# A change to a kernel

A Trainium2 kernel in raw Bass. Each change is traced through the code before it is run; then its result is given, and at the end why.

## The inputs

From the reference program:

~~~python
D_MODEL = 1024
BATCH = 1
SEQ = 512
DEPTH = 1
POOL_WINDOWS = (2, 4, 8, 16)
POOL_GROUPS = len(POOL_WINDOWS)
POOL_WIDTH = D_MODEL // 2
POOL_GW = POOL_WIDTH // POOL_GROUPS
N_HEADS = 16
HEAD_DIM = 64
N_KV_GROUPS = 2
HPG = N_HEADS // N_KV_GROUPS
NSA_WIDTH = N_HEADS * HEAD_DIM
KV_WIDTH = N_KV_GROUPS * HEAD_DIM
CMP_LEN = 32
CMP_STRIDE = 16
CMP_HIDDEN = 256
SEL_BLOCK = 64
N_SEL = 16
WINDOW = 512
Q_BLOCK = 64
SEL_BONUS = 1e4
NEG_INF = -1e30
ROPE_THETA = 10000.0
D_FF = 4 * D_MODEL
RMS_EPS = 1e-6
IN_SIZES = (POOL_WIDTH, NSA_WIDTH, KV_WIDTH, KV_WIDTH, KV_WIDTH, KV_WIDTH, KV_WIDTH, KV_WIDTH, 3 * N_HEADS, 2 * D_MODEL)
N_IN = sum(IN_SIZES)
IN_SPLITS = tuple(int(v) for v in np.cumsum(IN_SIZES)[:-1])
N_FOX_HEADS = 8
N_SB_HEADS = 8
FOX_WIDTH = N_FOX_HEADS * HEAD_DIM
SB_WIDTH = N_SB_HEADS * HEAD_DIM
N_GROUPS = 4
EXPERTS_PER_GROUP = 4
N_EXPERTS = N_GROUPS * EXPERTS_PER_GROUP
TOP_K_EXPERTS = 2
D_FF_EXPERT = D_MODEL // 2
Q_BLOCK_2 = 128
N_MOD = 6
def setup_inputs(seed=0):
    out = dict(first_inputs(seed))
    for name, value in second_inputs(seed + 1).items():
        if name != "x":
            out[name + "_2"] = value
    return out
def setup_inputs(seed=0):
    import zlib
    import numpy as np
    out = dict(_drawn_inputs(seed))
    spreads = {}
    factors = {'pe_k': 8.0,
     'pe_v': 2.815,
     'ada_b_2': 3.143,
     'norm1_g_2': 8.0,
     'b_forget_2': 8.0,
     'norm2_g_2': 4.841,
     'router_group_b_2': 64.0,
     'router_expert_b_2': 8.0,
     'final_g_2': 7.649}
    for name, (base, spread) in spreads.items():
        noise = np.random.default_rng([zlib.crc32(name.encode()), seed]).standard_normal(out[name].shape)
        drawn = base * np.exp(spread * noise) if base else spread * noise
        out[name] = jnp.asarray(drawn.astype(out[name].dtype))
    for name, factor in factors.items():
        out[name] = (out[name] * factor).astype(out[name].dtype)
    return out
~~~

## The kernel

This version passes the check below. Parts that the changes do not touch are left out, as marked.

~~~python
from contextlib import ExitStack
import numpy as np
import concourse.bass as bass
from concourse import mybir
F32 = mybir.dt.float32
F32R = mybir.dt.float32r
BF16 = mybir.dt.bfloat16
I32 = mybir.dt.int32
U32 = mybir.dt.uint32
ALU = mybir.AluOpType
ACT = mybir.ActivationFunctionType
AX = mybir.AxisListType.X
S = 512
D = 1024
NEG = -1e30
EPS = 1e-6
NRAW = 5
NSPL = 4
NUNIT = 23
CMP = 31
PACK = (0, 512, 1024, 896)
# ... lines 22 to 27 stand in the diff
VG_MIX, VG_MLP, VG_FIN, V_PS, VG1, VG2, V_C, V_BF = 0, 8, 16, 24, 28, 36, 44, 52
class Mark:
    def __init__(self, sem, step=1):
        self.sem, self.step, self.n, self.at, self.counting = sem, step, 0, {}, True
    def up(self, *keys):
        self.n += self.step
        for k in keys:
            self.at[k] = self.n
        return self.sem, self.step
    def __call__(self, key):
        return self.sem, self.at.get(key, self.step) if self.counting else self.at[key]
class Dry:
# ... lines 40 to 42 left out
    scalar_tensor_tensor = tensor_copy = memset = reciprocal = tensor_reduce = reduce_max = nothing
# ... lines 44 to 53 left out
class Psum:
    def __init__(self, aps):
        self.aps, self.bank, self.prev = aps, {}, {}
        self.restart()
    def restart(self):
        self.ring, self.last = {}, [None] * 8
    def take(self, key, banks):
        self.ring[banks] = self.ring.get(banks, 0) + 1
        i = banks[self.ring[banks] % len(banks)]
        self.bank[key], self.prev[key] = i, self.last[i]
        self.last[i] = key
        return self.aps[i]
    def __getitem__(self, key):
        return self.aps[self.bank[key]]
def flat(a):
    return a.rearrange("p a b -> p (a b)")
# ... lines 70 to 117 left out
def build_program(nc, t, ctx):
    def sb(name, shape, dt=F32):
        return ctx.enter_context(nc.sbuf_tensor(name, shape, dt))
# ... lines 121 to 125 left out
    RS = sb("RS", [128, NSPL, 2, 1024], F32R)
    RH = sb("RH", [128, 2, 8, S], F32R)
    RAW = sb("RAW", [128, NRAW, 1024])
    X = sb("X", [128, 8, S])
    M = sb("M", [128, 8, S])
    PB = sb("PB", [128, 2, 1280])
    TB = sb("TB", [128, 3, 1280])
    PC = sb("PC", [128, 4, S])
    TAB = sb("TAB", [128, 2, S])
    VV = sb("VV", [128, 2, S])
    TMP = sb("TMP", [128, 4, S])
    identf = sb("identf", [128, 128])
    rotT = sb("rotT", [128, 128])
    onesf = sb("onesf", [128, 128])
    ntri = sb("ntri", [128, 128])
    nones = sb("nones", [128, 128])
    sltm = sb("sltm", [128, 128])
    identb = sb("identb", [128, 128], BF16)
    maskb = sb("maskb", [128, 128], BF16)
    maskt = sb("maskt", [128, 128], BF16)
    trib = sb("trib", [128, 128], BF16)
    onesb = sb("onesb", [128, 128], BF16)
    vecs = sb("vecs", [128, 64])
    modt = sb("modt", [128, 48])
    gsc = sb("gsc", [128, 32])
    small = sb("small", [128, 64])
    RT = sb("RT", [128, 704])
# ... lines 153 to 159 stand in the diff
    with nc.sbuf_tensor("RA", [128, 2, 8, S], F32R) as RA:
        pass
    RAW2 = sb("RAW2", [128, 8, 1024])
    ps = Psum([ctx.enter_context(nc.psum_tensor(f"ps{i}", [128, 512], F32))[:, :] for i in range(8)])
    P = mark("pe_done")
    HI = mark("act_weights_hi")
    A = mark("act_done")
    LOV = mark("dve_weights_lo")
    V = mark("dve_done")
    LOP = mark("pool_weights_lo")
# ... lines 170 to 176 stand in the diff
    XS = [mark(f"unit_rows_landed{i}", 16) for i in range(2)]
    YS = [mark(f"unit_rows_stored{i}", 16) for i in range(2)]
    XE = [mark(f"extra_rows_landed{i}", 16) for i in range(2)]
    YE = [mark(f"extra_rows_stored{i}", 16) for i in range(2)]
    GAT = [mark(f"token_rows_landed{i}", 16) for i in range(4)]
# ... lines 182 to 184 left out
    IDX = {(name, u): n for n, (name, u, _) in enumerate(plan)}
    raws = [RAW[:, i, :] for i in range(NRAW)] + [RAW2[:, i, :] for i in range(8)]
    raws += [flat(M[:, 2 * j:2 * j + 2, :]) for j in range(4)] + [flat(PC[:, 2:4, :]), TB[:, 2, 0:1024]]
# ... lines 188 to 202 left out
    LOADS, SPLITS = [[] for _ in plan], [[] for _ in plan]
# ... lines 204 to 216 left out
    def freed(key):
        return A(("ev", key)) if ("ev", key) in A.at else V(("ev", key))
    def hi_half(act, n):
# ... lines 220 to 222 left out
        act.activation(RS[:, spl[n], 0, :], raws[slot[n]], ACT.Copy).then_inc(*HI.up(n))
# ... lines 224 to 234 left out
    def splits_pool(pool, n):
        for i in SPLITS[n]:
            if lo_by[i] == "pool":
                lo_half(pool, i, LOP)
# ... lines 239 to 245 stand in the diff
    CTB = TB[:, 2, 384:508]
    MCB = TB[:, 2, 508:636]
    HIDS = [TB[:, 1, 0:256], TB[:, 1, 640:896]]
    HT = TB[:, 1, 256:512].rearrange("p (c n) -> p c n", c=2)
    T0, T1 = TB[:, 1, 512:574], TB[:, 1, 576:638]
    SCQ = [PB[:, 0, 0:512], PB[:, 0, 512:1024]]
    SCW = [PB[:, 1, 0:512], PB[:, 1, 512:1024]]
    gts = GTS.rearrange("p (i h b) -> p i h b", i=4, b=3)
    mcb = MCB.rearrange("p (i n) -> p i n", i=4)
    UU, UA, UB, UC = PB[:, 0, 0:512], PB[:, 0, 512:1024], PB[:, 1, 0:512], PB[:, 1, 512:1024]
    WP, ICT = TB[:, 0, 0:512], TB[:, 1, 0:64]
    CA = small[:, 8:16]
    MROW = PC[:, 0:3, :]
    ZEROS = TB[:, 2, 0:1024]
    ADB = RT[:, 512:560]
    QA = KB = PC
    VA = [VV[:, 0, :], VV[:, 1, :], TAB[:, 0, :], TAB[:, 1, :]]
    FB = [TMP[:, 0, :], TMP[:, 1, :]]
    ABT = TMP[:, :, :].rearrange("p a n -> p (a n)")[:, 0:1280]
    RW, RK, IO = flat(VBK[:, :, :])[:, 0:160], flat(KCZ[:, :, :])[:, 0:64], flat(VBK[:, :, :])[:, 160:288]
    G2, GF, G2B = flat(TAB[:, :, :]), flat(VV[:, :, :]), flat(TMP[:, 2:4, :])
# ... lines 267 to 269 left out
    HROWS = [PB[:, 0, 0:1024], PB[:, 1, 0:1024], TB[:, 0, 0:1024], TB[:, 1, 0:1024]]
    XIN, YOUT = [PB[:, 0, 0:1024], PB[:, 1, 0:1024]], [TB[:, 0, 0:1024], TB[:, 1, 0:1024]]
    XH = [RH[:, :, 0:2, :], RH[:, :, 2:4, :]]
    AH = [RH[:, :, 4, :], RH[:, :, 5, :]]
    GU = [PC[:, 0, :], PC[:, 1, :]]
    OB = [[flat(PC[:, 0:2, :]), flat(PC[:, 2:4, :])], [flat(TMP[:, 0:2, :]), flat(TMP[:, 2:4, :])],
          [PB[:, 0, 0:1024], PB[:, 1, 0:1024]], [TB[:, 0, 0:1024], TB[:, 1, 0:1024]]]
# ... lines 277 to 292 left out
        before = [m.n for m in own]
# ... lines 294 to 302 left out
    def tensor(pe):
        ps.restart()
        def take(key, banks=ALL8):
            b = ps.take(key, banks)
            if ps.prev[key] is not None:
                pe.wait_ge(*freed(ps.prev[key]))
            return b
# ... lines 310 to 357 left out
        def row_sums(key, acc, banks=ALL8):
# ... lines 359 to 362 left out
        def spread(key, j, banks=ALL8):
            b = take(key, banks)
            pe.wait_ge(*V(("dg", key)))
            pe.matmul(b[:, :], onesf[:, :], TMP[:, j, :], start=True, stop=True).then_inc(*P.up(key))
        def second(u):
# ... lines 368 to 370 left out
            if u < 10:
                b = take(("rot", u), RB6)
                pe.wait_ge(*V(("rope1", u)))
                pe.matmul(b[:, :], rotT[:, :], TMP[:, j, :], start=True, stop=True).then_inc(*P.up(("rot", u)))
# ... lines 375 to 402 left out
        def compress_out():
            for kv in range(2):
# ... lines 405 to 410 left out
                if kv == 0:
                    pe.wait_ge(*LD["cw2"](0))
# ... lines 413 to 417 left out
                    pe.matmul(b[:, 0:62], rotT[:, :], T0, start=True, stop=True).then_inc(*P.up(("ckr", 0)))
# ... lines 419 to 443 left out
        for i, u in enumerate(QKV):
            dense("w_qkv", u, RH, 0, 8, (lambda k: V(("h", k))) if i == 0 else None, RB6)
            if i == 1:
                pe.wait_ge(*LD["onesf"](0))
# ... lines 448 to 450 left out
                pe.wait_ge(*LD["identf"](0))
                pe.wait_ge(*LD["rotT"](0))
# ... lines 453 to 464 left out
        def attend(tag, N, head, needs, values, start, odd_bank):
            def meet_values(m, js):
                for j in js:
                    c, w = PACK[j], 512 - 128 * j
                    for q in (m, m + 1):
# ... lines 470 to 477 left out
                        last = pe.matmul(b[r0:r0 + 64, 128 * j:512], va, TB[:, q % 3, c:c + w], start=first,
                                         stop=False, skip_group_check=True)
                if js[-1] == 3:
                    last.then_inc(*P.up((tag + "pv", m), (tag + "pv", m + 1)))
            for n in range(N + 3):
                if n % 2 == 0 and n >= 4:
                    meet_values(n - 4, (2, 3))
                for i in (3, 2, 1, 0):
                    if n < N:
                        q, k = head(n)
                        w = 128 * (i + 1)
                        b = take((tag + "sc", n, i), (i,))
# ... lines 490 to 493 left out
                        pe.matmul(b[:, w - 128:w], identb[:, :], maskb[:, :], start=False, stop=True).then_inc(
# ... lines 495 to 497 left out
                if 1 <= n <= N:
                    m = n - 1
                    for j in (0, 1, 3, 2):
                        bi, o = TPL[j]
                        if o == 0:
                            take((tag + "tp", m, bi), (bi,))
                        for ii in range(j, 4):
                            if j == 0:
                                pe.wait_ge(*V((tag + "pt", m, ii)))
                            last = pe.transpose(ps.aps[bi][:, o + 128 * (ii - j):o + 128 * (ii - j) + 128],
                                                PB[:, m % 2, OFF[ii] + 128 * j:OFF[ii] + 128 * j + 128],
# ... lines 509 to 535 stand in the diff
            pe.matmul(b[:, :], WP[:, 128 * u:128 * u + 128], UC, start=True, stop=True).then_inc(*P.up(("yp", u)))
        for m in range(8):
            if m >= 4:
                dense("w_u", m - 4, RH, 0, 8)
                if m == 4:
# ... lines 541 to 544 left out
            if m % 2 == 1:
                dense("w_nsa", m - 1, RA, 0, 8, (lambda k: V(("ev", ("o", k)))) if m == 1 else None)
                dense("w_nsa", m, RA, 0, 8)
        second_u(3)
        for m in range(8):
            dense("w_ga", m, RH, 0, 8)
            if m % 2 == 1:
                dense("w_pp", m // 2, RA, 0, 4, (lambda k: V(("ya", k))) if m == 1 else None)
        for m in range(8):
            dense("w_out", m, RH, 0, 8, (lambda k: V(("mg", k)) if k % 2 == 0 else G(("mg", k))) if m == 0 else None)
        def ada_unit(u):
# ... lines 556 to 561 left out
            if u % 16 == 0:
                take(("ada", J), (7,))
            pe.wait_ge(*LANDED[slot[n]](n))
            for c in range(2):
                cc = 2 * half + c
                last = pe.matmul(ps["ada", J][32 * cc:32 * cc + 1, :], CA[:, k:k + 1],
                                 raws[slot[n]][:, 512 * c:512 * c + 512], start=(k == 0), stop=(k == 7),
                                 skip_group_check=True)
            last.then_inc(*P.up(("fed", n), ("ada", J)))
        for f in range(4):
# ... lines 572 to 578 left out
            if f == 3:
                b = take("modt", RB)
                pe.wait_ge(*LD["modt"](0))
                pe.transpose(b[:, 0:48], TMP[0:48, 0, 0:128], identf[0:48, 0:48]).then_inc(*P.up("modt"))
# ... lines 583 to 622 left out
        def sb_suffix(m):
            SPt = PB[:, m % 2, :]
            pe.wait_ge(*G(("mk", m)))
            for j in (0, 1, 3, 2):
# ... lines 627 to 629 left out
                pe.matmul(b[:, o:o + w], ntri[:, :], SPt[:, PACK[j]:PACK[j] + w], start=False, stop=False,
                          skip_group_check=True)
# ... lines 632 to 634 left out
                last = pe.matmul(b[:, o:o + 128], identb[:, :], maskt[:, :], start=False, stop=True,
                                 skip_group_check=True)
                if j != 1:
                    last.then_inc(*P.up(("su", m, x)))
        def sb_values(n):
            b = take(("so", n // 2), (6, 7))
            for j in range(4):
                for m in (n - 3, n - 2):
# ... lines 643 to 647 left out
                    last = pe.matmul(b[r0:r0 + 64, 128 * j:512], VA[j][:, 64 * m:64 * m + 64],
                                     TB[:, m % 3, PACK[j]:PACK[j] + 512 - 128 * j], start=(j == 0), stop=False,
                                     skip_group_check=True)
            last.then_inc(*P.up(("so", n // 2), ("sbv", n - 3), ("sbv", n - 2)))
        pe.wait_ge(*LD["ntri"](0))
        pe.wait_ge(*LD["nones"](0))
# ... lines 654 to 694 left out
        for ii in range(4):
            last = pe.matmul(b[:, 64:80], onesb[:, :], MB[:, 16 * ii:16 * ii + 16], start=False, stop=(ii == 3),
                             skip_group_check=True)
# ... lines 698 to 715 left out
        def up(u, name, bi):
            d = XH[u % 2]
            b = take((name, u), (bi,))
            for c in range(4):
                n = IDX[name, (u, c)]
                s = spl[n]
                pe.wait_ge(*HI(n))
                for kk in range(2):
                    k = 2 * c + kk
                    if k in (0, 4) and name == "w_gate":
                        pe.wait_ge(*V(("xh", u, k // 4)))
                    xh, xlo = (d[:, x, k // 4, 128 * (k % 4):128 * (k % 4) + 128] for x in (0, 1))
                    wh, wl = (RS[:, s, x, 512 * kk:512 * kk + 512] for x in (0, 1))
                    pe.matmul(b[:, :], xh, wh, start=(k == 0), stop=False)
                    pe.matmul(b[:, :], xlo, wh, start=False, stop=False)
                    if kk == 0:
                        pe.wait_ge(*lo(n))
                    last = pe.matmul(b[:, :], xh, wl, start=False, stop=(k == 7))
                last.then_inc(*P.up(("fed", n), (name, u)))
# ... lines 735 to 774 left out
    def scalar(act):
        def evict(key, out, func=ACT.Copy, rows=slice(0, 128), cols=slice(0, 512), also=(), **kw):
            act.wait_ge(*P(key))
            act.activation(out, ps[key][rows, cols], func, **kw).then_inc(*A.up(("ev", key), *also))
        def square(tag, k, out, **kw):
            act.activation(out, X[:, k, :], ACT.Square, **kw).then_inc(*A.up((tag, k)))
        def root(key, col, src=None):
            act.wait_ge(*P(key))
            act.activation(NR[:, col:col + 4], ps[key][:, 0:4], ACT.Sqrt, bias=small[:, 0:1], scale=1.0 / D).then_inc(
                *A.up(("ev", key)))
        act.dma_start(vecs[:, :], t["vecs"]).then_inc(*LD["vecs"].up(0))
        act.wait_ge(*LD["vecs"](0))
        for k in range(8):
            if k % 2 == 0:
                act.wait_ge(*XL[k // 2](0))
            act.activation(RH[:, 0, k, :], X[:, k, :], ACT.Copy, scale=GM_VECS(VG_MIX, k)).then_inc(*A.up(("h", k)))
# ... lines 791 to 799 left out
        def cmp_front(Q):
# ... lines 801 to 804 left out
            if Q >= 2:
                act.wait_ge(*P(("cb", Q - 2)))
            evict(("cs", Q), SCQ[Q % 2])
            act.wait_ge(*V(("cmax", Q)))
            act.activation(W, W, ACT.Exp).then_inc(*A.up(("cexp", Q)))
        def cmp_back(Q):
            if Q == 0:
                act.wait_ge(*G("masks"))
# ... lines 813 to 840 left out
        evict(("vt", 13), VV[:, 1, :])
        def attend(tag, N, added, first, done):
            for n in range(N + 3):
                if n % 2 == 0 and n >= 4:
                    done(n - 3)
                if n < N:
                    for i in (3, 2, 1, 0):
                        w = 128 * (i + 1)
                        pd = PB[:, n % 2, OFF[i]:OFF[i] + w]
                        key = (tag + "sc", n, i)
                        act.wait_ge(*V((tag + "mx", n, i)))
                        if added:
                            pass
                        elif i == 3 and n >= 2:
                            act.wait_ge(*P((tag + "tp", n - 2, 6)))
                        elif i == 3 and n == 0:
                            act.wait_ge(*first)
                        mx, sm = stat[:, 0, n % 2, i:i + 1], stat[:, 1, n % 2, i:i + 1]
                        if added:
                            act.activation(pd, pd, ACT.Exp, bias=mx, scale=-1.0, accum_out=sm).then_inc(
                                *A.up((tag + "ex", n, i)))
                        else:
                            act.activation(pd, ps[key][:, 0:w], ACT.Exp, bias=mx, accum_out=sm).then_inc(
                                *A.up((tag + "ex", n, i), ("ev", key)))
                if 1 <= n <= N:
                    m = n - 1
                    if m >= 3:
                        act.wait_ge(*P((tag + "pv", m - 3)))
                    for bi, c, w, js in ((4, 0, 512, (0,)), (5, 512, 512, (1, 3)), (6, 1024, 256, (2,))):
                        key = (tag + "tp", m, bi)
# ... lines 871 to 885 stand in the diff
            act.wait_ge(*V(("ev", (name, m))))
            act.activation(TMP[:, m % 4, :], TMP[:, m % 4, :], ACT.Sigmoid).then_inc(*A.up(("sg", name, m)))
        def scaled_y(u):
            evict(("yp", u), PC[:, u, :], scale=GM_VECS(V_PS, u))
        for m in range(8):
# ... lines 891 to 901 left out
        for u in range(4):
            act.wait_ge(*A(("ev", ("yp", u))))
            act.activation(RA[:, 0, u, :], PC[:, u, :], ACT.Copy).then_inc(*A.up(("yh", u)))
        def merged_hi(k, tag):
            act.wait_ge(*G((tag + "sum", k)))
            act.activation(RH[:, 0, k, :], M[:, k, :], ACT.Copy).then_inc(*A.up((tag, k)))
# ... lines 908 to 918 left out
        for m in range(8):
# ... lines 920 to 924 left out
            else:
                if m >= 3:
                    act.wait_ge(*(V(("sq2", m - 2)) if m - 2 == 7 else G(("sq2", m - 2))))
                elif m == 1:
                    act.wait_ge(*G(("mgsum", 7)))
                square("sq2a", m, TMP[:, m % 2, :])
            act.activation(RA[:, 0, m, :], X[:, m, :], ACT.Copy, scale=GM_VECS(VG_MLP, m)).then_inc(*A.up(("ha", m)))
        act.activation(CA, vecs[:, V_C:V_C + 8], ACT.Sigmoid).then_inc(*A.up("ca"))
# ... lines 933 to 942 left out
        for f in range(4):
            for m in range(8):
# ... lines 945 to 958 left out
                act.activation(RH[:, 0, m, :], TMP[:, 2 + i, :], ACT.Copy).then_inc(*A.up(("fh", 8 * f + m)))
# ... lines 960 to 966 left out
            for m in range(8):
                splits_act(act, IDX["w_ff2", 8 * f + m])
                if f == 3:
# ... lines 970 to 974 left out
                    else:
# ... lines 976 to 980 left out
                        act.wait_ge(*(V(("sq3", 7)) if m == 7 else G(("sq3", m))))
# ... lines 982 to 985 left out
        act.activation(NR[:, 4:8], NR[:, 4:8], ACT.Sqrt, bias=small[:, 0:1], scale=1.0 / D).then_inc(*A.up("n2r"))
        for k in range(8):
            act.wait_ge(*V(("h2w", k)))
            act.activation(RH[:, 0, k, :], TMP[:, k % 4, :], ACT.Identity, bias=modt[:, k:k + 1]).then_inc(
                *A.up(("h2", k)))
        def fin_z(name, u, scale, free):
# ... lines 992 to 994 left out
            act.activation(M[0:64, 2 * u, :], ps[name, u][0:64, :], ACT.Copy, scale=scale).then_inc(*A.up((name, u)))
            act.activation(M[64:128, 2 * u + 1, :], ps[name, u][64:128, :], ACT.Copy, scale=scale).then_inc(
# ... lines 997 to 1006 left out
        act.activation(TMP[0:8, 1, :], TMP[0:8, 1, :], ACT.Exp, scale=-1.0).then_inc(*A.up("fexp"))
        act.wait_ge(*A("fexp"))
        act.activation(TMP[0:8, 1, :], TMP[0:8, 1, :], ACT.Ln, bias=small[0:8, 1:2]).then_inc(*A.up("fln"))
# ... lines 1010 to 1016 left out
        def fox_done(m):
            if m % 2 == 1:
                act.wait_ge(*P(("fpv", m)))
                act.activation(RA[:, 0, m // 2, :], ps["fo", m // 2], ACT.Copy).then_inc(*A.up(("oh2", m // 2)))
# ... lines 1021 to 1028 left out
        def sb_logs(n):
# ... lines 1030 to 1037 left out
            act.activation(ABT, ABT, ACT.Exp, scale=-1.0).then_inc(*A.up(("absexp", n)))
            act.wait_ge(*A(("absexp", n)))
            act.activation(ABT, ABT, ACT.Ln, bias=small[:, 1:2]).then_inc(*A.up(("absln", n)))
        def sb_weights(m):
            if m >= 3:
                act.wait_ge(*P(("sbv", m - 3)))
            for x in (0, 1, 2):
                _, o, w = SEGS[x]
                key = ("su", m, x)
                act.wait_ge(*P(key))
                act.activation(TB[:, m % 3, o:o + w], ps["z", m, x][:, 0:w], ACT.Exp).then_inc(
# ... lines 1049 to 1052 left out
        for n in range(10):
# ... lines 1054 to 1057 left out
            if n >= 3 and n % 2 == 1:
                k = n // 2
                act.wait_ge(*P(("so", k)))
                act.activation(RA[:, 0, 3 + k, :], ps["so", k], ACT.Copy).then_inc(*A.up(("sh", k)))
        def gate(name, m):
# ... lines 1063 to 1065 left out
            elif m >= 4:
                act.wait_ge(*G(("mg2sum", m - 4)))
# ... lines 1068 to 1090 left out
        for m in range(8):
# ... lines 1092 to 1095 left out
            else:
                if m >= 3:
                    act.wait_ge(*G(("sq5", m - 2)))
                elif m == 1:
                    act.wait_ge(*G(("mg2sum", 7)))
# ... lines 1101 to 1107 left out
        for k in range(8):
            act.wait_ge(*V(("htw", k)))
            act.activation(M[:, k, :], M[:, k, :], ACT.Identity, bias=modt[:, 24 + k:25 + k]).then_inc(*A.up(("ht", k)))
# ... lines 1111 to 1114 left out
        act.activation(RG["gx"], RG["gx"], ACT.Exp).then_inc(*A.up("gx"))
        act.wait_ge(*V("ex"))
        act.activation(RG["ex"], RG["ex"], ACT.Exp).then_inc(*A.up("ex"))
# ... lines 1118 to 1124 left out
        def prep(u):
            for hf in range(2):
# ... lines 1127 to 1129 left out
                act.activation(XH[u % 2][:, 0, hf, :], ps["xt", u, hf], ACT.Copy).then_inc(*A.up(("xh", u, hf)))
# ... lines 1131 to 1136 left out
        def experts(u0, u1):
# ... lines 1138 to 1144 left out
            for u in range(u0, u1):
# ... lines 1146 to 1160 left out
                act.activation(AH[u % 2][:, 0, :], ps["at", u], ACT.Copy).then_inc(*A.up(("ah", u)))
# ... lines 1162 to 1166 left out
        def normed(i):
            act.wait_ge(*V(("q3", i)))
            act.activation(OB[i][0], OB[i][0], ACT.Copy, scale=small[:, 16 + i:17 + i]).then_inc(*A.up(("q4", i)))
        for i in range(4):
            act.wait_ge(*V(("y2", i)))
            act.activation(OB[i][1], OB[i][0], ACT.Square, accum_out=small[:, 16 + i:17 + i]).then_inc(*A.up(("q1", i)))
            act.wait_ge(*A(("q1", i)))
            act.activation(small[:, 16 + i:17 + i], small[:, 16 + i:17 + i], ACT.Sqrt, bias=small[:, 0:1],
                           scale=1.0 / D).then_inc(*A.up(("fin", i)))
            if i in (1, 2):
                normed(i - 1)
    def vector(dve):
        def tt(out, a, b, op, *keys):
            dve.tensor_tensor(out, a, b, op).then_inc(*V.up(*keys))
        def after(*keys):
            for k in keys:
                dve.wait_ge(*V(k))
        def row_root(key):
            dve.wait_ge(*A(("ev", key)))
            dve.reciprocal(NR[:, 0:4], NR[:, 0:4]).then_inc(*V.up(("rr", key)))
# ... lines 1187 to 1192 left out
        for k in range(8):
            dve.wait_ge(*A(("h", k)))
            dve.scalar_tensor_tensor(RH[:, 1, k, :], X[:, k, :], GM_VECS(VG_MIX, k), hif(RH[:, 0, k, :]), ALU.mult,
# ... lines 1196 to 1208 left out
        def rope_second(u):
# ... lines 1210 to 1214 left out
            else:
                dve.wait_ge(*G(("ropec", u)))
            dve.wait_ge(*P(("rot", u)))
            tt(TMP[:, j, :], ps["rot", u], TAB[:, 1, :], ALU.mult, ("ev", ("rot", u)))
            after(("ev", ("rot", u)))
            if u < 8:
                tt(X[:, u, :], TMP[:, j, :], TMP[:, 2 + j, :], ALU.add, ("q", u))
                return
# ... lines 1223 to 1229 stand in the diff
            if kv == 0:
                dve.wait_ge(*A(("ev", ("rmsb", 1))))
            else:
                after(("cmp", 0))
            src = ps["w_qkv", u]
            for g in range(2):
                h = slice(64 * g, 64 * g + 64)
# ... lines 1237 to 1239 left out
            if kv == 0:
                dve.wait_ge(*LD["pe2"](0))
            for lp in range(16):
                o = FP[kv][:, lp * 62:lp * 62 + 62].rearrange("p (g n) -> p g n", g=2)
                dve.tensor_scalar(o, F2[:, :, 2 * lp:2 * lp + 481:16], PE2[:, kv * 16 + lp:kv * 16 + lp + 1], None,
                                  ALU.add).then_inc(*V.up(("cmp", kv)))
        def fin(u):
# ... lines 1247 to 1249 left out
            elif v == 14:
# ... lines 1251 to 1257 left out
            elif u < 12:
# ... lines 1259 to 1297 left out
        def cmp_front(Q):
# ... lines 1299 to 1304 left out
            if Q == 0:
                dve.wait_ge(*LD["mcb"](0))
            dve.wait_ge(*P(("ct", Q)))
            for i in range(4):
                tt(W4[:, i], B4[:, i], mcb[:, i, :].unsqueeze(1).broadcast_to([128, 4, 32]), ALU.add, ("ev", ("ct", Q)))
# ... lines 1310 to 1320 left out
            dve.reciprocal(SR, SR).then_inc(*V.up(("c9", Q)))
            after(("c9", Q))
            S4 = SR.rearrange("p (i h) -> p i h", i=4)
            tt(S4, S4, gts[:, :, 4 * Q:4 * Q + 4, 0], ALU.mult, ("c10", Q))
# ... lines 1325 to 1327 left out
        for i, u in enumerate(QKV):
            splits_dve(dve, IDX["w_qkv", u])
            if i == 0:
                for k in range(1, 8):
                    dve.wait_ge(*A(("sqa", k)))
                    if k > 1:
                        after(("sq", k - 1))
                    tt(RST, RST, TMP[:, k % 2, :], ALU.add, ("sq", k))
            elif i == 1:
                row_root(("rms", 1))
# ... lines 1338 to 1345 stand in the diff
            for f in FIN.get(i, ()):
                fin(f)
            if i == 6:
                for c in range(8):
                    splits_dve(dve, IDX["w_c", c])
            elif i == 8:
# ... lines 1352 to 1356 left out
        def attend(tag, N, added, weight, done):
            for n in range(N + 3):
                if n % 2 == 0 and n >= 4:
                    done(n - 3)
                if n >= N:
                    continue
                mx, sm, rc = (stat[:, x, n % 2, :] for x in range(3))
                for i in (3, 2, 1, 0):
                    w = 128 * (i + 1)
                    key = (tag + "sc", n, i)
                    dve.wait_ge(*P(key))
                    if added is None:
                        dve.tensor_reduce(mx[:, i:i + 1], ps[key][:, 0:w], AX, ALU.max, negate=True).then_inc(
                            *V.up((tag + "mx", n, i)))
                        continue
                    if i == 3:
                        dve.wait_ge(*added[1](n))
                        if n >= 2:
                            dve.wait_ge(*P((tag + "tp", n - 2, 6)))
                    dve.tensor_tensor_reduce(out=PB[:, n % 2, OFF[i]:OFF[i] + w], in0=ps[key][:, 0:w],
                                             in1=added[0](n)[:, 0:w], scale=-1.0, scalar=3e38, op0=ALU.add,
                                             op1=ALU.min, accum_out=mx[:, i:i + 1]).then_inc(
                        *V.up(("ev", key), (tag + "mx", n, i)))
                dve.wait_ge(*A((tag + "ex", n, 0)))
                dve.reciprocal(rc, sm).then_inc(*V.up((tag + "rc", n)))
                after((tag + "rc", n))
                if weight is not None:
                    tt(rc, rc, weight(n), ALU.mult, (tag + "wt", n))
                    after((tag + "wt", n))
                for i in range(4):
                    w = 128 * (i + 1)
                    pd = PB[:, n % 2, OFF[i]:OFF[i] + w]
                    dve.tensor_scalar(pd, pd, rc[:, i:i + 1], None, ALU.mult).then_inc(*V.up((tag + "pt", n, i)))
# ... lines 1390 to 1399 stand in the diff
                dve.wait_ge(*P(("vt", 13)))
            elif name == "w_ga" and m >= 4:
                dve.wait_ge(*G(("mgsum", m - 4)))
            elif name == "w_ga":
                after(("mga", m + 4))
            elif m >= 4:
                after(("mga", m - 4))
            tt(TMP[:, m % 4, :], ps[name, m], RST, ALU.mult, ("ev", (name, m)))
        def merge_first(key, gate, m, tag):
            dve.wait_ge(*A(("sg", gate, m)))
            dve.wait_ge(*P(key))
            tt(M[:, m, :], TMP[:, m % 4, :], ps[key], ALU.mult, ("ev", key), (tag + "a", m))
# ... lines 1412 to 1415 left out
        def pooled(u):
# ... lines 1417 to 1423 left out
            while sh < w:
                dst = (UA, UB)[k % 2]
                dve.tensor_copy(dst[:, 0:sh], src[:, 0:sh]).then_inc(*V.up(("us", u, sh)))
                tt(dst[:, sh:], src[:, sh:], src[:, 0:512 - sh], ALU.add, ("us", u, sh))
# ... lines 1428 to 1483 left out
        dve.memset(ZEROS, 0.0).then_inc(*V.up("zeros"))
# ... lines 1485 to 1493 left out
        for f in range(4):
            for m in range(8):
# ... lines 1496 to 1505 left out
                if x >= 2:
                    dve.wait_ge(*(G(("ft", x - 2)) if i else A(("fh", x - 2))))
# ... lines 1508 to 1525 left out
            for m in range(8):
# ... lines 1527 to 1536 left out
                if f == 0 and m == 1:
                    for h in range(2):
                        dve.memset(M[:, 4 * h:4 * h + 4, :], 0.0).then_inc(*V.up("kz2"))
# ... lines 1540 to 1546 left out
        dve.reciprocal(NR[:, 4:8], NR[:, 4:8]).then_inc(*V.up("n2b"))
# ... lines 1548 to 1580 left out
        dve.tensor_tensor_scan(TMP[0:8, 3, :], TMP[0:8, 2, :], TMP[0:8, 0, :], 0.0, ALU.add, ALU.add).then_inc(
# ... lines 1582 to 1591 left out
                dve.tensor_copy(VA[i], ps[name, i]).then_inc(*V.up(("ev", (name, i))))
# ... lines 1593 to 1601 left out
        def sb_softplus(n):
# ... lines 1603 to 1605 left out
            for x, o, w in SEGS:
                dve.scalar_tensor_tensor(PB[:, n % 2, o:o + w], ps["z", n, x][:, 0:w], 0.0, ABT[:, o:o + w], ALU.max,
                                         ALU.add).then_inc(*V.up(("sps", n)))
# ... lines 1609 to 1631 left out
        for m in range(8):
            splits_dve(dve, IDX["w2_out", m])
            dve.wait_ge(*P(("w2_out", m)))
            dve.scalar_tensor_tensor(X[:, m, :], ps["w2_out", m], modt[:, 16 + m:17 + m], X[:, m, :], ALU.mult,
                                     ALU.add).then_inc(*V.up(("ev", ("w2_out", m))))
# ... lines 1637 to 1644 left out
        for k in range(8):
            if k == 0:
                dve.wait_ge(*P(("rmsb", 5)))
            elif k == 7:
                dve.wait_ge(*G(("mg2", 7)))
# ... lines 1650 to 1681 left out
        def rinv(a):
            step()
            dve.reciprocal(a, a).then_inc(*chain())
# ... lines 1685 to 1719 left out
        dve.tensor_tensor_scan(xi, xe, xa, 0.0, ALU.add, ALU.add).then_inc(*chain())
# ... lines 1721 to 1799 left out
        def normed(i):
            ss = small[:, 16 + i:17 + i]
            dve.wait_ge(*A(("fin", i)))
            dve.reciprocal(ss, ss).then_inc(*V.up(("q3", i)))
# ... lines 1804 to 1810 left out
        for i in range(4):
            A_, B_ = OB[i]
            dve.wait_ge(*GAT[i](1))
            for hf in range(2):
                h = slice(512 * hf, 512 * hf + 512)
                dve.wait_ge(*P(("xr", i, hf)))
                dve.scalar_tensor_tensor(A_[:, h], A_[:, h], WK[:, 0, i:i + 1], ps["xr", i, hf], ALU.mult,
                                         ALU.add).then_inc(*V.up(("y1", i)))
            after(("y1", i))
            dve.scalar_tensor_tensor(A_, B_, WK[:, 1, i:i + 1], A_, ALU.mult, ALU.add).then_inc(*V.up(("y2", i)))
# ... lines 1821 to 1823 left out
    def gpsimd(pool):
        def tt(out, a, b, op, *keys):
            pool.tensor_tensor(out, a, b, op).then_inc(*G.up(*keys))
        for dst, src, ld in ((identb[:, :], identf[:, :], "identf"), (maskb[:, :], PC[:, 2, 0:128], "maskb"),
                             (maskt[:, :], PC[:, 2, 128:256], "maskt"), (trib[:, :], sltm[:, :], "sltm"),
                             (onesb[:, :], onesf[:, :], "onesf")):
            pool.wait_ge(*LD[ld](0))
            pool.tensor_copy(dst, src).then_inc(*G.up("masks"))
        lo_half(pool, 1, LOP)
        def fin(u):
            v = pend[0]
            if v is not None and v < 8:
                if v == 0:
                    pool.wait_ge(*LD["tab"](0))
                elif v >= 2:
# ... lines 1839 to 1843 left out
        for i, u in enumerate(QKV):
            splits_pool(pool, IDX["w_qkv", u])
            for f in FIN.get(i, ()):
                fin(f)
            if i == 6:
# ... lines 1849 to 1854 stand in the diff
        def merged_lo(k, tag):
            if k % 2:
                pool.wait_ge(*A((tag, k)))
                tt(RH[:, 1, k, :], M[:, k, :], hif(RH[:, 0, k, :]), ALU.subtract, (tag, k))
        def add_square(tag, k):
            if 1 <= k < 7:
                pool.wait_ge(*A((tag + "a", k)))
                if k > 1:
                    pool.wait_ge(*G((tag, k - 1)))
                tt(RST, RST, TMP[:, k % 2, :], ALU.add, (tag, k))
# ... lines 1865 to 1903 left out
        def inside(n):
            pool.wait_ge(*V(("sps", n)))
            if n == 0:
                pool.wait_ge(*LD["sltm"](0))
# ... lines 1908 to 1963 left out
    def sync(sp):
# ... lines 1965 to 1970 left out
        def load(n):
            name, u, _ = plan[n]
            r, before = slot[n], raw_prev[n]
            if before is None and r >= NRAW:
                if r < NRAW + 8:
                    sp.wait_ge(*P(("w2_sb", 7)))
                elif r < NRAW + 12:
# ... lines 1978 to 1981 left out
            elif before is not None and plan[before][2] == "raw":
                sp.wait_ge(*P(("fed", before)))
            elif before is not None:
# ... lines 1985 to 1987 left out
            elif n >= moe0:
# ... lines 1989 to 1999 left out
        for i in range(4):
            sp.dma_start(X[:, 2 * i:2 * i + 2, :], t["xT"][:, 2 * i:2 * i + 2, :]).then_inc(*XL[i].up(0))
            if i < 2:
                load(i)
        for name, dst in (("onesf", onesf), ("identf", identf), ("rotT", rotT)):
# ... lines 2005 to 2011 stand in the diff
        for n in range(first_ff):
            loads(plan[n][:2])
        zeroed = 0
        for n in range(first_ff, first_sb):
            loads(plan[n][:2])
            if plan[n][0] == "w_ff1" and zeroed < 2 * NUNIT - 16:
                if zeroed == 0:
                    sp.wait_ge(*V("zeros"))
# ... lines 2020 to 2044 left out
        for i in range(4):
            if i < 2:
                sp.wait_ge(*G(("q5", i)))
# ... lines 2048 to 2055 left out
    for body, _ in engines:
# ... lines 2057 to 2065 left out
def tiles(w, pad=0):
    w = np.asarray(w)
    if pad:
        w = np.concatenate([w, np.zeros((w.shape[0], pad), w.dtype)], axis=1)
    K, N = w.shape[0] // 128, w.shape[1] // 128
# ... lines 2071 to 2077 left out
def cols(v, n):
    return np.asarray(v).reshape(n, 128).T
def constants():
    f = np.float32
    c = {}
    c["identf"] = np.eye(128, dtype=f)
    r = np.zeros((128, 128), f)
# ... lines 2085 to 2089 left out
                r[64 * b + d - 32, 64 * b + d] = 1
    c["rotT"] = r
    c["onesf"] = np.ones((128, 128), f)
    i, j = np.arange(128)[:, None], np.arange(128)[None, :]
    c["ntri"] = -(i >= j).astype(f)
# ... lines 2095 to 2100 stand in the diff
        ang = (pos.astype(f)[:, None] * inv[None, :]).astype(f)
        ang = np.concatenate([ang, ang], axis=-1)
        return np.cos(ang).T.astype(f), np.sin(ang).T.astype(f)
    co, si = table(np.arange(S))
    c["tab"] = np.stack([np.concatenate([co, co]), np.concatenate([si, si])], axis=1)
    co, si = table(np.arange(CMP) * 16 + 31)
    c["ctb"] = np.concatenate([np.tile(co, (2, 2)), np.tile(si, (2, 2))], axis=1)
    tt_ = np.arange(S).reshape(4, 128).T[:, :, None]
    n = np.arange(32)[None, None, :]
    c["mcb"] = np.where((16 * n + 31 > tt_) | (n == 31), NEG, 0.0).astype(f).reshape(128, 128)
    c["ict"] = np.tile(np.concatenate([1.0 / np.minimum(np.arange(16) + 1, w) for w in (2, 4, 8, 16)]).astype(f), (128, 1))
    rk = np.zeros((128, 64), f)
# ... lines 2113 to 2118 left out
def layout(i):
# ... lines 2120 to 2122 left out
    u, q, kc, vc, ks, vs, kw, vw, g, gm = np.split(w, np.cumsum([512, 1024, 128, 128, 128, 128, 128, 128, 48]), axis=1)
    a["w_qkv"] = tiles(np.concatenate([q, ks, kw, kc, vc, vs, vw, g], axis=1), pad=80)
    ck = [np.asarray(i[n])[0].reshape(4, 4, 128, 256).transpose(0, 2, 1, 3).reshape(4, 128, 1024)
          for n in ("w_ck1", "w_cv1")]
    a["w_c"] = np.concatenate(ck)
    c2 = np.asarray(i["w_ck2"])[0].reshape(2, 128, 64).transpose(1, 0, 2)
    v2 = np.asarray(i["w_cv2"])[0].reshape(2, 128, 64).transpose(1, 0, 2)
    a["cw2"] = np.concatenate([c2, c2, v2], axis=2)
    a["pe2"] = np.concatenate([np.asarray(i[n])[0].reshape(16, 128).T for n in ("pe_k", "pe_v")], axis=1)
# ... lines 2132 to 2185 left out
~~~

## The check

Each version is built for the chip and then run in the instruction-level simulator with its race detector on. The run must end, and the outputs must be finite and agree with the reference within bounds. A version can fail by a data race, a semaphore race, a deadlock, NaN or inf, wrong values, a read of memory that it has not written, or a refusal by the build. The simulator fills memory that was never written with NaN and refuses most reads of bytes that still belong to an earlier tile. The race detector takes semaphore waits and drains, with what follows from them, as order. Queue order serves between TensorE's matmuls and transposes, except in the row-tile case below; on another engine it does not order a compute instruction's write after an earlier compute instruction's read, whatever the distance. It also counts as data races, when nothing orders them, two engines on one PSUM bank and 32-partition quadrant, reads included; two matmuls from different row tiles of one tiling mode into one bank and quadrant; and two Pool instructions in which different Q7 cores both read or both write the same 16 partitions, the cores being counted from each operand's start partition. A wait on an engine's compute instruction covers its earlier compute instructions. Most reads of SBUF or PSUM bytes last written under another tensor's name are refused, padding included.

## Change 1, to the kernel above

~~~diff
--- before.py
+++ after.py
@@ -22,6 +22,8 @@
 OFF = (0, 128, 384, 768)
 TPL = ((4, 0), (5, 0), (6, 0), (5, 384))
 SEGS = ((0, 0, 512), (1, 512, 512), (2, 1024, 256))
+NBK = {3: (0, 0), 2: (1, 0), 0: (1, 384), 1: (2, 0)}
+TPX = ((0, 0), (1, 0), (2, 0), (1, 384))
 SBP = ((0, 0), (1, 0), (2, 0), (1, 384))
 QKV = (10, 11, 14, 0, 1, 2, 3, 4, 5, 6, 7, 8, 9, 12, 13)
 ALL8 = (0, 1, 2, 3, 4, 5, 6, 7)
@@ -153,7 +155,7 @@
     PE2 = sb("PE2", [128, 32])
     KCZ = sb("KCZ", [128, 4, 32])
     VBK = sb("VBK", [128, 4, 128])
-    stat = sb("stat", [128, 3, 2, 4])
+    stat = sb("stat", [128, 3, 4, 4])
     MB = sb("MB", [128, 80], BF16)
     POS = sb("POS", [128, 8], U32)
     EXI = sb("EXI", [1, 8], I32)
@@ -170,7 +172,7 @@
     G = mark("pool_done")
     XL = [mark(f"x_landed{i}", 16) for i in range(4)]
     LD = {n: mark(f"landed_{n}", 16) for n in (
-        "vecs", "onesf", "identf", "rotT", "tab", "ntri", "nones", "sltm", "maskb", "maskt", "pe2", "mcb", "cw2",
+        "vecs", "onesf", "identf", "rotT", "tab", "ntri", "nones", "sltm", "maskb", "maskz", "maskt", "pe2", "mcb", "cw2",
         "ctb", "wp", "ict", "mod", "modt", "adab", "nf", "fb0", "fb1", "rw", "rk", "io", "g2r", "g2b", "gfb")}
     ZERO = mark("slots_zeroed", 16)
     SCAT = mark("rows_scattered", 16)
@@ -239,7 +241,9 @@
     RST, GTS = RT[:, 0:512], RT[:, 512:704]
     NR = small[:, 32:56]
     SQ2 = PB[:, 0, 0:512]
-    Kz = M[:, :, :].rearrange("p (b g r) n -> p b g r n", b=2, g=2)
+    Kd = M[:, 0:4, :].rearrange("p (b g) n -> p b g n", b=2)
+    MZ = M[:, 7, :]
+    PN = [[PB[:, 0, :], PB[:, 1, :]], [TB[:, 2, :], flat(M[:, 4:7, :])[:, 0:1280]]]
     F2 = PB[:, 0, 0:1024].rearrange("p (g n) -> p g n", g=2)
     FP = (PB[:, 1, 0:992], TB[:, 0, 0:992])
     CW2 = TB[:, 2, 0:384].rearrange("p (c n) -> p c n", c=2)
@@ -509,27 +513,61 @@
                                                 identf[:, :])
                         if j != 1:
                             last.then_inc(*P.up((tag + "tp", m, bi)))
-        def nsa_start(m):
-            if m % 4 == 0:
-                pr = m // 4
+        def nsa_scores(s):
+            pr, br = s // 2, s % 2
+            if s == 0:
+                pe.wait_ge(*V(("q", 0)))
+            if s < 2:
+                pe.wait_ge(*V(("k", 8 + br)))
+            for i in (3, 2, 0, 1):
+                x, o = NBK[i]
+                w = 128 * (i + 1)
+                for a in range(2):
+                    b = ps["ns", s, a, x] if o else take(("ns", s, a, x), (0, 1, 2, 3, 4, 5, 6))
+                    h = slice(64 * a, 64 * a + 64)
+                    pe.matmul(b[:, o:o + w], X[h, pr, 128 * i:128 * i + 128], Kd[h, br, pr // 4, 0:w], start=True,
+                              stop=True).then_inc(*P.up(("nsc", s, a, i)))
+        def nsa_turn(s):
+            for a in range(2):
+                pe.wait_ge(*G(("npt", s, a)))
+                for j in (0, 1, 3, 2):
+                    x, o = TPX[j]
+                    b = ps["ntp", s, a, x] if o else take(("ntp", s, a, x), (0, 1, 2, 3, 4, 5, 6))
+                    for ii in range(j, 4):
+                        c = OFF[ii] + 128 * j
+                        last = pe.transpose(b[:, o + 128 * (ii - j):o + 128 * (ii - j) + 128],
+                                            PN[s % 2][a][:, c:c + 128], identf[:, :])
+                    if j != 1:
+                        last.then_inc(*P.up(("ntp", s, a, x)))
+        def nsa_values(s):
+            pr, br = s // 2, s % 2
+            if br == 0:
                 b = take(("o", pr), (7,))
-                pe.wait_ge(*V("vbk"))
-                pe.wait_ge(*A(("ev", ("cb", pr // 2))))
+                if pr == 0:
+                    pe.wait_ge(*V("vbk"))
+                    pe.wait_ge(*A(("ev", ("cb", 3))))
                 pe.matmul(b[:, :], VBK[:, 2 * (pr // 4) + pr % 2, :], PC[:, pr // 2, :], start=True, stop=False,
                           skip_group_check=True)
-            return False
-        def nsa_needs(n):
-            br, g = (n // 2) % 2, n // 16
-            if n == 0:
-                return [V(("q", 0)), V(("k", 8)), G("masks")]
-            return [V(("k", 9))] if n == 2 else []
-        def nsa_values(q, j):
-            br = (q // 2) % 2
-            if j == 0 and q in (0, 2):
+            if s < 2:
                 pe.wait_ge(*A(("ev", ("vt", 12 + br))))
-            return VV[:, br, 128 * j + 64 * (q // 16):128 * j + 64 * (q // 16) + 64]
-        attend("n", 32, lambda n: (X[:, n // 4, :], Kz[:, (n // 2) % 2, n // 16, n % 2, :]), nsa_needs, nsa_values,
-               nsa_start, lambda m: ("o", m // 4))
+            b = ps["o", pr]
+            for j in range(4):
+                x, _ = TPX[j]
+                for a in range(2):
+                    if j < 3:
+                        pe.wait_ge(*freed(("ntp", s, a, x)))
+                    last = pe.matmul(b[64 * a:64 * a + 64, 128 * j:512],
+                                     VV[:, br, 128 * j + 64 * (pr // 4):128 * j + 64 * (pr // 4) + 64],
+                                     TB[:, a, PACK[j]:PACK[j] + 512 - 128 * j], start=False, stop=False,
+                                     skip_group_check=True)
+            last.then_inc(*P.up(("npv", s)))
+        for n in range(18):
+            if n < 16:
+                nsa_scores(n)
+            if n >= 2:
+                nsa_values(n - 2)
+            if 1 <= n <= 16:
+                nsa_turn(n - 1)
         def second_u(u):
             b = take(("yp", u))
             pe.wait_ge(*V(("uc", u)))
@@ -871,15 +909,23 @@
                         act.wait_ge(*P(key))
                         act.activation(TB[:, m % 3, c:c + w], ps.aps[bi][:, 0:w], ACT.Copy).then_inc(
                             *A.up(("ev", key), *[(tag + "T", m, j) for j in js]))
-        def nsa_done(m):
-            if m % 4 == 3:
-                act.wait_ge(*P(("npv", m)))
-                act.activation(RA[:, 0, m // 4, :], ps["o", m // 4], ACT.Copy).then_inc(*A.up(("oh", m // 4)))
-        attend("n", 32, False, P(("cb", 3)), nsa_done)
-        act.wait_ge(*P(("ntp", 31, 6)))
+        for n in range(18):
+            for a in range(2 if n < 16 else 0):
+                for i in (3, 2, 0, 1):
+                    pd = PN[n % 2][a][:, OFF[i]:OFF[i] + 128 * (i + 1)]
+                    mx, sm = (stat[:, x, 2 * (n % 2) + a, i:i + 1] for x in (0, 1))
+                    act.wait_ge(*V(("nmx", n, a, i)))
+                    act.activation(pd, pd, ACT.Exp, bias=mx, scale=-1.0, accum_out=sm).then_inc(*A.up(("nex", n, a, i)))
+            for a in range(2 if 1 <= n <= 16 else 0):
+                evict(("ntp", n - 1, a, 2), TB[:, a, 1024:1280], cols=slice(0, 256))
+            if n >= 3 and n % 2 == 1:
+                k = n // 2 - 1
+                act.wait_ge(*P(("npv", n - 2)))
+                act.activation(RA[:, 0, k, :], ps["o", k], ACT.Copy).then_inc(*A.up(("oh", k)))
+        act.wait_ge(*P(("nsc", 15, 1, 1)))
         for i in range(4):
             act.dma_start(X[:, 2 * i:2 * i + 2, :], t["xT"][:, 2 * i:2 * i + 2, :]).then_inc(*XL[i].up(1))
-        act.wait_ge(*P(("npv", 31)))
+        act.wait_ge(*P(("npv", 15)))
         act.dma_start(WP, t["w_pool"]).then_inc(*LD["wp"].up(0))
         act.dma_start(ICT, t["ict"]).then_inc(*LD["ict"].up(0))
         def sigmoid(name, m):
@@ -1223,7 +1269,7 @@
             for g in range(2):
                 for p in range(2):
                     h = slice(64 * g, 64 * g + 64)
-                    tt(Kz[64 * p:64 * p + 64, u - 8, g, p, :], TMP[h, j, :], TMP[h, 2 + j, :], ALU.add, ("k", u))
+                    tt(Kd[64 * p:64 * p + 64, u - 8, g, :], TMP[h, j, :], TMP[h, 2 + j, :], ALU.add, ("k", u))
         def blocks(u):
             kv = u - 10
             dve.wait_ge(*P(("w_qkv", u)))
@@ -1338,8 +1384,6 @@
                 dve.wait_ge(*LD["identf"](0))
                 after(("rr", ("rms", 1)))
                 diagonal(("rmsb", 1), 0, 3)
-                for h in range(2):
-                    dve.memset(M[:, 4 * h:4 * h + 4, :], 0.0).then_inc(*V.up("kzero"))
                 dve.memset(PB[:, 1, :], 0.0).then_inc(*V.up("scz"))
                 dve.memset(TB[:, 1, 0:1024], 0.0).then_inc(*V.up("scz2"))
                 dve.wait_ge(*LD["tab"](0))
@@ -1390,10 +1434,47 @@
         def out_lo(key, k, hi):
             dve.wait_ge(*hi)
             tt(RA[:, 1, k, :], ps[key], hif(RA[:, 0, k, :]), ALU.subtract, ("ev", key))
-        def nsa_done(m):
-            if m % 4 == 3:
-                out_lo(("o", m // 4), m // 4, A(("oh", m // 4)))
-        attend("n", 32, None, lambda n: gts[:, :, 2 * (n // 4) + n % 2, 1 + (n // 2) % 2], nsa_done)
+        def nsa_shift(n):
+            if n == 0:
+                dve.wait_ge(*LD["maskz"](0))
+                dve.wait_ge(*P(("cb", 3)))
+            elif n >= 2:
+                dve.wait_ge(*P(("ntp", n - 2, 1, 2)))
+            for i in (3, 2, 0, 1):
+                x, o = NBK[i]
+                w = 128 * (i + 1)
+                for a in range(2):
+                    dve.wait_ge(*P(("nsc", n, a, 0 if i == 2 else i)))
+                    dve.tensor_tensor_reduce(out=PN[n % 2][a][:, OFF[i]:OFF[i] + w], in0=ps["ns", n, a, x][:, o:o + w],
+                                             in1=MZ[:, 512 - w:512], scale=-1.0, scalar=3e38, op0=ALU.add, op1=ALU.min,
+                                             accum_out=stat[:, 0, 2 * (n % 2) + a, i:i + 1]).then_inc(
+                        *V.up(("nmx", n, a, i), ("ev", ("ns", n, a, x))))
+        def nsa_weight(n, a):
+            pr, br = n // 2, n % 2
+            sm, rc = (stat[:, x, 2 * (n % 2) + a, :] for x in (1, 2))
+            dve.wait_ge(*A(("nex", n, a, 1)))
+            dve.reciprocal(rc, sm).then_inc(*V.up(("nrc", n, a)))
+            after(("nrc", n, a))
+            tt(rc, rc, gts[:, :, 2 * pr + a, 1 + br], ALU.mult, ("nwt", n, a))
+        def nsa_out(n, a, x):
+            key = ("ntp", n, a, x)
+            dve.wait_ge(*P(key))
+            dve.tensor_copy(TB[:, a, 512 * x:512 * x + 512], ps[key]).then_inc(*V.up(("ev", key)))
+        for n in range(18):
+            if n < 16:
+                nsa_shift(n)
+                nsa_weight(n, 0)
+            if 1 <= n <= 16:
+                nsa_out(n - 1, 0, 0)
+                nsa_out(n - 1, 0, 1)
+                nsa_out(n - 1, 1, 0)
+            if n < 16:
+                nsa_weight(n, 1)
+            if 1 <= n <= 16:
+                nsa_out(n - 1, 1, 1)
+            if n >= 3 and n % 2 == 1:
+                k = n // 2 - 1
+                out_lo(("o", k), k, A(("oh", k)))
         def scaled_gate(name, m):
             dve.wait_ge(*P((name, m)))
             if name == "w_gb" and m == 0:
@@ -1849,6 +1930,13 @@
                 for c in range(8):
                     splits_pool(pool, IDX["w_c", c])
         fin(None)
+        for n in range(16):
+            for a in range(2):
+                pool.wait_ge(*V(("nwt", n, a)))
+                for i in (3, 2, 0, 1):
+                    pd = PN[n % 2][a][:, OFF[i]:OFF[i] + 128 * (i + 1)]
+                    pool.tensor_scalar(pd, pd, stat[:, 2, 2 * (n % 2) + a, i:i + 1], None, ALU.mult).then_inc(
+                        *G.up(("npt", n, a)))
         def merged_sum(name, gate, m, tag):
             pool.wait_ge(*V((tag + "b", m)))
             tt(M[:, m, :], M[:, m, :], TMP[:, m % 4, :], ALU.add, (tag + "sum", m))
@@ -2005,7 +2093,7 @@
             const(name, dst[:, :])
         const("tab", TAB[:, :, :])
         for name, dst in (("ntri", ntri[:, :]), ("nones", nones[:, :]), ("sltm", sltm[:, :]),
-                          ("maskb", PC[:, 2, 0:128]), ("maskt", PC[:, 2, 128:256]), ("pe2", PE2[:, :]), ("mcb", MCB),
+                          ("maskb", PC[:, 2, 0:128]), ("maskz", MZ), ("maskt", PC[:, 2, 128:256]), ("pe2", PE2[:, :]), ("mcb", MCB),
                           ("cw2", CW2), ("ctb", CTB)):
             const(name, dst)
         first_ff, first_sb = IDX["w_ff1", 0], IDX["w2_qb", 0]
@@ -2095,6 +2183,7 @@
     c["nones"] = -np.ones((128, 128), f)
     c["sltm"] = (i < j).astype(f)
     c["maskb"] = np.where(j > i, NEG, 0.0).astype(f)
+    c["maskz"] = np.concatenate([np.zeros((128, 384), f), c["maskb"]], axis=1)
     c["maskt"] = np.where(i >= j, NEG, 0.0).astype(f)
     inv = np.power(f(10000.0), -np.arange(0, 64, 2, dtype=f) / f(64)).astype(f)
     def table(pos):
~~~

### Trace

1. Hunks in order.
- Constants `NBK`, `TPX`: tile to (bank index, column offset).
- `stat` grows to [128, 3, 4, 4].
- New semaphore `LD["maskz"]`.
- `Kz` replaced by `Kd` = M[:, 0:4]; `MZ` = M[:, 7]; `PN` = PB[:,0], PB[:,1], TB[:,2], M[:, 4:7] first 1280 columns.
- PE: `nsa_scores`, `nsa_turn`, `nsa_values` replace `attend("n")`; ring banks 0..6, bank 7 for `("o", pr)`; scores use K=64 at partitions 0 and 64.
- ACT: Exp in place on `PN`, evict of `("ntp", ., a, 2)` into TB[:, a, 1024:1280]; new waits before the X, WP, ICT loads.
- DVE rope writes `Kd`; the `kzero` memsets go.
- DVE: `nsa_shift`, `nsa_weight`, `nsa_out`.
- Pool: `tensor_scalar` on `PN` with `stat[:, 2]`.
- SP loads `maskz`; constant [128, 512].

2. Coverage and legality. `Kd[64p:64p+64, u-8, g]` is written for both p, g and u = 8, 9, so M[:, 0:4] is fully written without the memset. `MZ` comes by DMA, waited at n == 0. All buffers keep their tensor names. Pool touches SBUF only. `nsa_shift` has one PSUM input. Score operands `X[h]` and `Kd[h]` start on the same partition. Head 2pr+a lies in group pr//4, matching `Kd[h, br, pr // 4]`. `MZ[:, 512-w:512]` puts the triangle on the last 128 columns. The growth of `stat` is 48 bytes per partition.

3. Ring order on PE. The bank is count mod 7, the count incremented first.
- n=0 scores: (3,a0) 1, (3,a1) 2, (2,a0) 3, (2,a1) 4, i=0 reuses 3 and 4 at column 384, (1,a0) 5, (1,a1) 6.
- n=1 scores: counts 7..12, banks 0,1,2,3,4,5. turn(0): counts 13..18, banks 6,0,1 (a0), 2,3,4 (a1).
- n=2 scores: counts 19..24, banks 5,6,0,1,2,3. values(0). turn(1): 25..30.
Each take waits on the key six or seven takes back: the previous owner lies exactly seven takes earlier.

4. Row tiles in one bank? The Trainium skill, page PSUM, states that different row tiles may not write one bank together. a=0 and a=1 always take separate banks, and i=0 shares the bank of i=2 with the same a. A reused bank is ordered by `freed(prev)`, which follows the earlier matmuls through the DVE or ACT wait on P. In values both a have K=128 and differ only in output partitions. Closed.

5. PE write against DVE read in bank x=1. For i=2 DVE waits `("nsc", n, a, 0)`, the later write into that bank. `("ev", ("ns", n, a, 1))` is set twice and keeps the later count, the i=0 read. No overlap remains.

6. Deadlock at the middle trips? PE scores(2): count 19 waits ns(1,a1,x2), given by shift(1). Counts 20, 21, 22 wait ntp(0,a0,x0..2): DVE `nsa_out(0,0,0)`, `(0,0,1)` in iteration 1 and the ACT evict in iteration 1. Counts 23, 24 wait ntp(0,a1,x0), (0,a1,x1); the last comes after `nsa_weight(1,1)`, which needs ACT exps of n=1, which need shift(1). All of these need only scores(1) and turn(0). turn(0) needs Pool npt(0,a) from weight(0,a), and takes 13..15 wait ns(0,a1,x2), ns(1,a0,x0), ns(1,a1,x0); 16..18 also shift(1). shift(1) needs only scores(1), whose takes 8..12 wait on shift(0). turn(1) count 25 waits ntp(0,a1,x2) from ACT iteration 1; 26.. wait shift(2), which waits `("ntp", 0, 1, 2)`, done. At n=16 turn(15) waits ns(15) keys and ntp(14,1,2). No cycle.

7. TB[:, a] rewrite against values reads. PE order: scores(n), values(n-2), turn(n-1). `nsa_out(n-1)` and the ACT evict wait P ntp(n-1), a later PE count than values(n-2). values waits `freed` for x=0,1,2; j=3 (PACK 896) lies in the x=1 copy, columns 512..1023. Ordered.

8. PN rewrite. shift(n) waits `("ntp", n-2, 1, 2)`, the last transpose of turn(n-2), which followed Pool's npt. For n=0 it waits `("cb", 3)`, covering PE reads of PB. For n=1 it writes TB[:,2] over CW2, CTB, MCB: CW2 is read by PE before nsc; MCB was read by DVE itself in `cmp_front`, followed by `after(("c9", Q))` on a later DVE instruction. The CTB readers are left out. M[:, 4:7] has no earlier writer here.

9. `stat` reuse, slot 2(n%2)+a.
- mx: DVE write at n, ACT read at n-2, DVE waited nex(n-2,a,1), the last exp. Closed.
- sm: ACT write at n after nmx(n); DVE's reciprocal read at n-2 completed through `after(nrc)` before. Closed.
- rc: DVE write at n after Pool read at n-2, through ntp(n-2) and npt. `tt(rc, rc, ...)` follows `after(nrc)`. Closed.

10. Removed block's other effects. The old needs held `G("masks")` for `identb`/`maskb`, not used by the new scores. The `kzero` memsets were on M only. `A(("ev", ("cb", 3)))` covers cb 0..2.

11. X reload. ACT waits `("nsc", 15, 1, 1)`, the last PE read of X. WP and ICT wait npv 15. Bank 7: take waits `("ev", ("o", pr-1))` from `out_lo`, which waits ACT's `oh`, so ACT and DVE do not overlap there. PE take of o(1) at n=4 needs out_lo(0) in DVE iteration 3, reachable.

12. Pool neighbours. The check counts two Pool instructions, when nothing orders them, in which different cores both read or both write the same 16 partitions, cores counted from each operand's start partition. Every new operand starts at partition 0 with 128 partitions, so core k keeps its partitions; the Trainium skill, page GPSIMD Engine Reference, gives that mapping. The four scalings write disjoint columns and only read `stat`. Pool at n+2 rewrites PN after nwt(n+2), which follows shift's wait chain. No conflict.

13. ACT neighbours. The evicts write TB[:, a, 1024:1280] after P ntp. ACT reads bank x=2 while DVE reads x=0, 1: different banks. First writes into TB[:,0] (FP[1]) and TB[:,1] (HIDS, HT, T0) follow ntp(0), hence npt, nwt and all DVE work before shift(0) completed through `after(nrc)`. ACT's earlier accesses precede nex, covered too.

14. After attention. `merge_first` writes M[:, m] on DVE: M[:, 0:4] PE readers precede the P key waited; M[:, 4:7] last read by turn(15), likewise earlier; M[:, 7] read by DVE shift(15), completed through `after(("nrc", 15, 0))`. `pooled` writes PB (UA, UB) and UU/UC writers are left out; PE's last PB read is turn(14) and DVE waited ntp(15). The first ALL8 takes after attention each wait the last owner of their bank, all with ev keys.

15. Values. shift stores -(s+mask) and min = -max; Exp with scale -1 and bias -max gives exp(s+mask-max). Masked entries give 1e30 negated, exp 0, finite. Accumulation in bank 7 starts with the full VBK matmul; transposes with first flags stay in banks 0..6. A `start=True` at column 384 clears bits only, not the i=2 data.

16. Weighing. No printed line shows a race, cycle or wrong index. The riskiest new access is the shared score bank at column 384, closed by `P(("nsc", n, a, 0 if i == 2 else i))`; next is the TB[:,2] overwrite at n=1, whose earlier readers are partly left out. The forecast is a pass.

Verdict before the run: it passes the check (chance of passing: 66 in 100).

### Result

The version passed the check. It also gave the right result on a Trainium2 chip.

## Why change 1 passed

A near version failed with a data race:

~~~text
PsumBankConflict: PSUM bank conflict (core 0): DVE READ(ps3) and the earlier PE WRITE(ps3) both use PSUM bank 3, partitions 0-31, and nothing orders them: the earlier instruction is PE instruction #483 and engine DVE is only synchronized with PE instructions through #481.
Prior Instruction I-1975 :  PE Matmult out=[dt.float32@ps3_set+384:[[512, 128], [1, 128]]] in=[dt.float32@M_set:[[4096, 64], [1, 128]], dt.float32@X_set:[[4096, 64], [1, 128]]] start_tensor_calc=True stop_tensor_calc=True tile_size=(64, 128) tile_position=(0, 0)  update:S[pe_done]++1
[cut]
~~~

From that version to this one:

~~~diff
--- before.py
+++ after.py
@@ -1445,5 +1445,5 @@
                 w = 128 * (i + 1)
                 for a in range(2):
-                    dve.wait_ge(*P(("nsc", n, a, i)))
+                    dve.wait_ge(*P(("nsc", n, a, 0 if i == 2 else i)))
                     dve.tensor_tensor_reduce(out=PN[n % 2][a][:, OFF[i]:OFF[i] + w], in0=ps["ns", n, a, x][:, o:o + w],
                                              in1=MZ[:, 512 - w:512], scale=-1.0, scalar=3e38, op0=ALU.add, op1=ALU.min,
~~~

The tightest place is the shared score bank. `NBK` gives tile 2 `(1, 0)` and tile 0 `(1, 384)`: one bank, columns 0..383 and 384..511. PE issues tiles in the order `(3, 2, 0, 1)`, so tile 0 is written after tile 2. The DVE read of tile 2 in `nsa_shift` must wait for both writes, and `P(("nsc", n, a, 0 if i == 2 else i))` does that.

The rule comes from the Trainium skill, page PSUM: two engines may not use one bank and 32-partition quadrant at once, even on disjoint columns. The message applies the same rule.

The near version waited on `("nsc", n, a, i)`. At n=0 the ring gives tile 2 of a=0 bank 3. The message names a PE write at `ps3_set+384`, 128 columns, `tile_size=(64, 128)` at (0, 0): tile 0 of a=0. DVE was synchronized through #481, PE wrote at #483. With one matmul for (2, a=1) between them, #481 fits the tile 2 matmul of a=0. The message cuts off the DVE instruction. Of the two DVE reads of this bank in `nsa_shift(0)`, that of tile 0 waits for this write, which leaves the read of tile 2. No chip run of the near version is shown; that page reports a collision error and wrong data for such overlaps. The corrected version gave the right result on a chip.

The trace in hindsight. Step 5 decided it, with the banks counted in step 3: bank 3 for tile 2, a=0, matches the message.

Step 2 is false in one number: `stat` grows from 24 to 48 fp32 values, which is 96 bytes per partition, not 48. Step 3's "six or seven takes back" is loose: the previous owner lies seven takes back. Step 6 names the wrong keys at n=16: no scores are issued there, so the six takes of turn(15) wait on ns(15,a1,x2), ntp(14,a0,x0..2), ntp(14,a1,x0) and ntp(14,a1,x1), not on ntp(14,a1,x2). DVE and ACT give these in iteration 15, so no cycle follows. None of the three changes the verdict.

Steps 8 (CTB readers, "M[:, 4:7] has no earlier writer here"), 10 (`("cb", 3)` covering 0..2), 13 and 14 (UU/UC writers) rested partly on left-out lines. The pass settles those for the check.

To carry over. When a change packs two matmul outputs into one PSUM bank and 32-partition quadrant at different columns, check that each ScalarE or VectorE read of that bank is ordered after every PE write into it that is not itself ordered behind the read, not only after the write of its own columns.
